# A change to a kernel

A Trainium2 kernel in Tile. Each change is traced through the code before it is run; then its result is given, and at the end why.

## The inputs

From the reference program:

~~~python
D_MODEL = 1024
BATCH = 1
SEQ = 2048
DEPTH = 1
DEC_BATCH = 8
DEC_SEQ = 16
PAST_LEN = 512
CHUNK = 64
D_MIX = 2 * D_MODEL
HEAD_DIM = 64
D_A = 3 * D_MIX // 8
H_A = D_A // HEAD_DIM
R_W = 64
R_A = 64
GN_EPS = 64e-5
D_B = 3 * D_MIX // 8
H_B = D_B // HEAD_DIM
N_GROUPS = 2
HPG = H_B // N_GROUPS
D_STATE = 128
CONV_W = 4
CONV_DIM = D_B + 2 * N_GROUPS * D_STATE
D_C = D_MIX - D_A - D_B
H_C = D_C // HEAD_DIM
SB_BLOCK = 128
W_SHIFT = 3 * D_A + R_W + R_A
O1 = W_SHIFT
O2 = O1 + D_A
O3 = O2 + D_B
O4 = O3 + CONV_DIM
O5 = O4 + H_B
O6 = O5 + D_C
O7 = O6 + D_C
O8 = O7 + D_C
N_IN = O8 + D_C
IN_SPLITS = (O1, O2, O3, O4, O5, O6, O7, O8)
kernel_name = 'hybrid_rwkv7_mamba2_stickbreaking_stream_step'
_first_inputs = setup_inputs
_narrow_inputs = setup_inputs
~~~

The reference program's inputs, by name, type and shape:

~~~text
x_prompt: float32 [1, 2048, 1024]
x_sample: float32 [8, 16, 1024]
state_rwkv: float32 [1, 8, 12, 64, 64]
state_rwkv_shift: float32 [1, 8, 1, 2432]
state_ssm: float32 [1, 8, 12, 64, 128]
state_conv: float32 [1, 8, 3, 1280]
cache_sb_k: float32 [1, 8, 8, 512, 64]
cache_sb_v: float32 [1, 8, 8, 512, 64]
norm_w: float32 [1, 1024]
w_in: float32 [1, 1024, 7308]
w_out: float32 [1, 2048, 1024]
rwkv_mu: float32 [1, 2432]
rwkv_w0: float32 [1, 768]
rwkv_w2: float32 [1, 64, 768]
rwkv_a0: float32 [1, 768]
rwkv_a2: float32 [1, 64, 768]
rwkv_k_k: float32 [1, 768]
rwkv_k_a: float32 [1, 768]
rwkv_r_k: float32 [1, 12, 64]
rwkv_ln_w: float32 [1, 768]
rwkv_ln_b: float32 [1, 768]
ssm_conv_w: float32 [1, 4, 1280]
ssm_conv_b: float32 [1, 1280]
ssm_dt_bias: float32 [1, 12]
ssm_A_log: float32 [1, 12]
ssm_D: float32 [1, 12]
ssm_norm_w: float32 [1, 768]
sb_q_norm_w: float32 [1, 64]
sb_k_norm_w: float32 [1, 64]
~~~

## The kernel

This version passes the check below. Parts that the changes do not touch are left out, as marked.

~~~python
import math
from contextlib import ExitStack
import concourse.bass as bass
import concourse.tile as tile
from concourse import mybir
F32 = mybir.dt.float32
F32R = mybir.dt.float32r
BF16 = mybir.dt.bfloat16
I32 = mybir.dt.int32
AF = mybir.ActivationFunctionType
ALU = mybir.AluOpType
AX = mybir.AxisListType
PSUM = bass.MemoryType.PSUM
DRAM = bass.MemoryType.DRAM
D = 1024
SEQ = 2048
NS = 8
LS = 16
PAST = 512
NTOK = SEQ + NS * LS
WSH = 2432
C_R, C_K, C_V, C_LO, C_G = 0, 768, 1536, 2304, 2432
C_Z, C_X, C_DT = 3200, 3968, 5248
C_Q, C_SK, C_SV, C_SG = 5260, 5772, 6284, 6796
KAPPA = math.exp(-0.5)
NEG = -1.0e30
V_MU, V_W0, V_A0, V_KK, V_KA, V_RK, V_LNW, V_LNB = 0, 19, 25, 31, 37, 43, 49, 55
V_CW, V_CB, V_NW, V_SNW, V_QW, V_N = 61, 101, 111, 119, 125, 126
class Unit:
    def __init__(self, g, c0, n):
        self.c0, self.n = c0, n
        self.np = max(0, min(n, g.np - c0))
        self.s = self.np < n
        self.ncp = self.np // 64
        self.nch = n // 64
        self.tag = "s" if self.np == 0 else ""
class Group:
    def __init__(self, p0, np_, sample, pieces, units):
        self.p0, self.np, self.s = p0, np_, sample
        self.n = np_ + (NS * LS if sample else 0)
        self.nt = self.n // 128
        self.tiles = [(128 * i, p0 + 128 * i if 128 * i < np_ else None) for i in range(self.nt)]
        cut = lambda sizes: [Unit(self, sum(sizes[:i]), m) for i, m in enumerate(sizes)]
        self.pieces, self.units = cut(pieces), cut(units)
        self.pn = max(pieces)
    def tok(self, c):
        return self.p0 + c if c < self.np else SEQ + c - self.np
    def segs(self, c0, n):
        r = []
        if c0 < self.np:
            r.append((c0, min(n, self.np - c0), self.tok(c0)))
        if c0 + n > self.np:
            a = max(c0, self.np)
            r.append((a, c0 + n - a, self.tok(a)))
        return r
GROUPS = [
    Group(0, 512, True, [320, 320], [256, 256, 128]),
    Group(512, 512, False, [512], [256, 256]),
    Group(1024, 512, False, [512], [256, 256]),
    Group(1536, 512, False, [512], [256, 256]),
]
UN = 256
def build(tc, nc, A, O):
    ctx = ExitStack()
    with ctx:
        _build(ctx, tc, nc, A, O)
def _build(ctx, tc, nc, A, O):
    V, S, G, T, Y = nc.vector, nc.scalar, nc.gpsimd, nc.tensor, nc.sync
    cp = ctx.enter_context(tc.tile_pool(name="const", bufs=1))
    ph = ExitStack()
    cp1 = ph.enter_context(tc.tile_pool(name="const1", bufs=1))
    pp = ph.enter_context(tc.tile_pool(name="psum", bufs=2, space=PSUM))
    dr = ctx.enter_context(tc.tile_pool(name="scratch", bufs=1, space=DRAM))
    def pd(cols=512):
        return pp.tile([128, 512], F32, name="pd", tag="pd", bufs=2)
    def pg():
        return pp.tile([128, 512], F32, name="pg", tag="pg", bufs=2)
    def pz():
        return pp.tile([128, 512], F32, name="pz", tag="pz", bufs=2)
    def py():
        return pp.tile([128, 512], F32, name="py", tag="py", bufs=2)
    def mm(out, lhsT, rhs, start=True, stop=True):
        T.matmul(out, lhsT, rhs, start=start, stop=stop, skip_group_check=True)
    def f32(ap):
        return ap.bitcast(F32)
    def const(shape, name, dt=F32, pool=cp1):
        return pool.tile(shape, dt, name=name)
    ident = const([128, 128], "ident", pool=cp)
    G.memset(ident, 1.0)
    G.affine_select(out=ident, in_=ident, pattern=[[-1, 128]], compare_op=ALU.is_equal, fill=0.0,
                    base=0, channel_multiplier=1)
    identb = const([128, 128], "identb", BF16, cp)
    V.tensor_copy(identb, ident)
    def trn(out, in_):
        k = in_.shape[0]
        T.transpose(out, in_, ident[0:k, 0:k])
    bd = const([128, 128], "bd")
    G.memset(bd, 1.0)
    bd3 = bd.rearrange("p (a b) -> p a b", b=16)
    G.affine_select(out=bd3, in_=bd3, pattern=[[-16, 8], [0, 16]], compare_op=ALU.is_ge, fill=0.0,
                    base=0, channel_multiplier=1)
    G.affine_select(out=bd3, in_=bd3, pattern=[[16, 8], [0, 16]], compare_op=ALU.is_ge, fill=0.0,
                    base=15, channel_multiplier=-1)
    tri = const([128, 128], "tri")
    G.memset(tri, 1.0)
    G.affine_select(out=tri, in_=tri, pattern=[[1, 128]], compare_op=ALU.is_ge, fill=0.0,
                    base=0, channel_multiplier=-1)
    tris = const([128, 128], "tris")
    G.memset(tris, 1.0)
    G.affine_select(out=tris, in_=tris, pattern=[[-1, 128]], compare_op=ALU.is_ge, fill=0.0,
                    base=-1, channel_multiplier=1)
# ... lines 112 to 148 left out
    G.memset(vrow, 0.0)
    def row(v0, n, ap):
        Y.dma_start(vrow[v0:v0 + n, :], ap)
    row(V_MU, 19, A["rwkv_mu"].rearrange("o (k c) -> (o k) c", c=128))
    for v0, nm in ((V_W0, "rwkv_w0"), (V_A0, "rwkv_a0"), (V_KK, "rwkv_k_k"), (V_KA, "rwkv_k_a"),
                   (V_LNW, "rwkv_ln_w"), (V_LNB, "rwkv_ln_b")):
        row(v0, 6, A[nm].rearrange("o (k c) -> (o k) c", c=128))
    row(V_RK, 6, A["rwkv_r_k"].rearrange("o (k h) d -> (o k) (h d)", h=2))
    row(V_CW, 40, A["ssm_conv_w"].rearrange("o i (k c) -> (o i k) c", c=128))
# ... lines 158 to 166 left out
    def vc(i):
        return vec[:, i:i + 1]
    vech = const([128, 128], "vech")
    V.tensor_scalar(vech, vec, 0.5, None, ALU.mult)
    kahn = const([128, 6], "kahn")
    V.tensor_scalar(kahn, vec[:, V_KA:V_KA + 6], -0.5, None, ALU.mult)
    kkn = const([128, 6], "kkn")
    V.tensor_scalar(kkn, vec[:, V_KK:V_KK + 6], -1.0, None, ALU.mult)
    def vh(i):
        return vech[:, i:i + 1]
# ... lines 177 to 184 left out
    S.activation(anb, anb, AF.Exp)
    V.tensor_scalar(anb, anb, -1.0, None, ALU.mult)
    dsk = const([128, 12], "dsk")
    Y.dma_start(dsk, A["ssm_D"].to_broadcast([128, 12]))
# ... lines 189 to 203 left out
    oT = O["dbg"] if "dbg" in O else dr.tile([16, 128, NTOK], F32, name="oT")
    qS = dr.tile([4, 128, 4, 2, 512], F32, name="qS")
    kS = dr.tile([4, 128, 4, 2, 512], F32, name="kS")
    qkS = [dr.tile([128, 4, 128], F32, name=f"qk{i}S") for i in range(2)]
    vS = dr.tile([NTOK, 512], F32, name="vS")
    acS = dr.tile([12, NTOK], F32, name="acS")
    gS = dr.tile([4, 128, NTOK], F32, name="gS")
    yS = dr.tile([NTOK, D], F32, name="yS")
    win = A["w_in"][0]
    wout = A["w_out"][0]
    xp = A["x_prompt"][0]
    xs = A["x_sample"].rearrange("b t d -> (b t) d")
    def xrows(p0):
        return xp[p0:p0 + 128, :] if p0 is not None else xs
    wp = ph.enter_context(tc.tile_pool(name="w", bufs=2))
    sp = ph.enter_context(tc.tile_pool(name="small", bufs=2))
    stg = tc.tile_pool(name="setup", bufs=1)
    with stg as st:
        a = st.tile([128, 2, 128], F32, name="a")
# ... lines 223 to 229 left out
        b = st.tile([120, 2, 128], F32, name="b")
# ... lines 231 to 237 left out
    def small_rsqrt(ss, n, scale, eps, tag):
        m = sp.tile([128, n], F32, name="rq_m", tag=tag + "m")
        y = sp.tile([128, n], F32, name="rq_y", tag=tag + "y")
        t = sp.tile([128, n], F32, name="rq_t", tag=tag + "t")
        V.tensor_scalar(m, ss, scale, eps, ALU.mult, ALU.add)
        V.tensor_scalar(y.bitcast(I32), m.bitcast(I32), -0.5, 1597463007.0, ALU.mult, ALU.add)
        for _ in range(3):
            V.tensor_tensor(t, y, y, ALU.mult)
            V.scalar_tensor_tensor(t, t, -0.5, m, ALU.mult, ALU.mult)
            V.scalar_tensor_tensor(y, t, 1.5, y, ALU.add, ALU.mult)
        return y
    def split(raw, hi, lo, eng_hi=None, eng_lo=None):
        (eng_hi or S.copy)(hi, raw)
        (eng_lo or V).tensor_tensor(lo, raw, f32(hi), ALU.subtract)
    def wtile(n):
        return [wp.tile([128, 536], F32 if nm == "wraw" else F32R, name=nm, tag=nm, bufs=4 if nm == "wraw" else 6)[:, 0:n]
                for nm in ("wraw", "whi", "wlo")]
    def tw(n):
        return wp.tile([128, 536], F32, name="tw", tag="tw", bufs=4)[:, 0:n]
    def wsplit(raw, hi, lo, eng):
        S.copy(hi, raw)
        eng.tensor_tensor(lo, raw, f32(hi), ALU.subtract)
        return hi, lo
    def wload(cols):
        res = []
        for half in range(2):
            raw, hi, lo = wtile(512)
            Y.dma_start(raw.rearrange("p (k c) -> p k c", c=128),
                        win[512 * half:512 * half + 512, cols:cols + 128].rearrange("(k p) c -> p k c", p=128))
            res.append([x.rearrange("p (k c) -> p k c", c=128) for x in wsplit(raw, hi, lo, G)])
        return res
# ... lines 269 to 281 left out
    def dense_t(h, w, c, n):
        hh, hl = h
        p = pd()
        for k in range(8):
            wh, wl = w[k // 4]
            mm(p[:, :n], wh[:, k % 4, :], hh[:, k, c:c + n], start=k == 0, stop=False)
            mm(p[:, :n], wh[:, k % 4, :], hl[:, k, c:c + n], start=False, stop=False)
            mm(p[:, :n], wl[:, k % 4, :], hh[:, k, c:c + n], start=False, stop=k == 7)
        return p
    def dense_n(h, w, c):
        hh, hl = h
        n, ws = w
        p = pd()
        for k in range(8):
            wh, wl = ws[k // 2]
            mm(p[:, :n], hh[:, k, c:c + 128], wh[:, k % 2, :], start=k == 0, stop=False)
            mm(p[:, :n], hh[:, k, c:c + 128], wl[:, k % 2, :], start=False, stop=False)
            mm(p[:, :n], hl[:, k, c:c + 128], wh[:, k % 2, :], start=False, stop=k == 7)
        return p
    def project_ab(t, nt, half, tiles, acc, xtile):
        n = 128 * nt
        cq = slice(512 * half, 512 * half + 512)
        ps = [acc() for _ in range(nt)]
# ... lines 305 to 323 left out
    def stage_h(g, hp):
        hh = hp.tile([128, 8, 640], F32R, name="hh", tag="hh")[:, :, 0:g.n]
        hl = hp.tile([128, 8, 640], F32R, name="hl", tag="hl")[:, :, 0:g.n]
        for b in range(0, g.nt, 2):
# ... lines 328 to 332 left out
            ss = sp.tile([128, 2, 2], F32, name="hss", tag="hss")
            for i, (c, p0) in enumerate(tl):
                for q in range(2):
                    x = tw(512) if q else wp.tile([128, 536], F32, name="wraw", tag="wraw", bufs=4)[:, 0:512]
# ... lines 337 to 339 left out
            s1 = sp.tile([128, 2], F32, name="hs1", tag="hs1")
# ... lines 341 to 352 left out
    def sb_piece(g, h, kind, j):
# ... lines 354 to 358 left out
        for b in range(0, g.nt, 2):
            tl = g.tiles[b:b + 2]
            nt = len(tl)
            raw = spool.tile([128, 2, 256], F32, name="sraw", tag="sraw", bufs=2)
# ... lines 363 to 368 left out
            if kind != "v":
                s4 = tw(256 * nt).rearrange("p (t d) -> p t d", d=64)
                G.tensor_tensor(s4, r4, r4, ALU.mult)
                ss = sp.tile([128, 8], F32, name="sss", tag="sss")
# ... lines 373 to 409 left out
    def sb_gate(g, h, j):
        w = wload(C_SG + 128 * j)
        for u in g.pieces:
            p = dense_t(h, w, u.c0, u.n)
            o = tw(u.n)
            silu2(o[:, :u.n], p[:, :u.n], u.n)
            for c, n, t in g.segs(u.c0, u.n):
                Y.dma_start(gS[j, :, t:t + n], o[:, c - u.c0:c - u.c0 + n])
    def silu2(out, p, n):
        s = tw(n)
        S.activation(s[:, :n], p, AF.Tanh, scale=0.5)
        V.scalar_tensor_tensor(out, s[:, :n], 1.0, p, ALU.add, ALU.mult)
    def w2load(pr):
        raw = wp.tile([128, 256], F32, name="w2l", bufs=1)
        hi = wp.tile([128, 256], F32R, name="w2h", bufs=1)
        lo = wp.tile([128, 256], F32R, name="w2o", bufs=1)
        for i, nm in enumerate(("rwkv_w2", "rwkv_a2")):
            Y.dma_start(raw[:, 128 * i:128 * i + 128],
                        A[nm][0, :, 128 * pr:128 * pr + 128].unsqueeze(0).to_broadcast([2, 64, 128]))
        return wsplit(raw, hi, lo, V)
# ... lines 430 to 445 left out
    NSCR = 2
    NCH = 10
    dA = [dr.tile([NCH * 8192 + 4096], F32, name=f"dA{i}") for i in range(NSCR)]
    dD = [[dr.tile([NCH * 8192 + 4096], F32, name=f"dD{i}{x}") for x in range(2)] for i in range(NSCR)]
    def diag_view(flat, c0, n, i):
        a = flat[8192 * c0 + 1040 * i:8192 * (c0 + n) + 1040 * i].rearrange("(b x) -> b x", x=4096)[:, 0:1024]
        return a.rearrange("b (s t) -> b s t", t=64)[:, :, 0:16]
    def chunk_view(flat, c0, n):
        return flat[8192 * c0:8192 * (c0 + n)].rearrange("(c p t) -> p c t", p=128, t=64)
    def rwkv_pre(g, h, pool):
        w = wload(C_LO)
        ws = pool.tile([128, g.n], F32R, name="ws", tag="ws", bufs=1)
        as_ = pool.tile([128, g.n], F32R, name="as", tag="as", bufs=1)
# ... lines 459 to 471 left out
    def rwkv_dense(g, h, pr, pool, nms, D):
        for nm in nms:
            c0 = {"k": C_K, "r": C_R, "v": C_V, "g": C_G}[nm]
            w = wload(c0 + 128 * pr)
            if nm == "v":
                full = pool.tile([128, g.n + 128], F32, name="usv", tag="usv", bufs=2)
# ... lines 478 to 481 left out
            else:
                D[nm] = o = pool.tile([128, g.n], F32, name="us" + nm, tag="us" + nm, bufs=2 if nm == "k" else 1)
# ... lines 484 to 490 left out
    def rwkv_prep(g, u, d, D, lo, pr, pool, NB, w2):
        n, np_, nch, ncp = u.n, u.np, u.nch, u.ncp
        ws, as_ = lo
        cu = slice(u.c0, u.c0 + n)
# ... lines 495 to 497 left out
        NT = 1 if g.s else 2
        def tmp(nm):
            return pool.tile([128, UN], F32, name=nm, tag=nm, bufs=NT)
# ... lines 501 to 506 left out
        r2 = sp.tile([128, 4], F32, name="r2", tag="r2")
        V.tensor_scalar(r2[:, 0:2 * nw], p[:, 0:2 * nw], 1e-24, None, ALU.max)
        V.reciprocal(r2[:, 0:2 * nw], r2[:, 0:2 * nw])
        rb = pool.tile([128, 2, 2, 64], F32, name="rb", tag="rb", bufs=NT)
# ... lines 511 to 531 left out
        EL = ELS = ELl = None
        if np_:
            EL = pool.tile([128, UN // 64, 65], F32, name="EL", tag="EL", bufs=NT)
            G.memset(EL[:, :, 0:1], 1.0)
            S.activation(EL[:, 0:ncp, 1:65], c[:, :np_].rearrange("p (c t) -> p c t", t=64), AF.Exp, scale=-KAPPA / 2)
            ELl = pool.tile([128, UN // 64], F32, name="ELl", tag="ELl", bufs=NB)
            G.tensor_copy(ELl[:, 0:ncp], EL[:, 0:ncp, 64])
        if u.s:
            ELS = pool.tile([128, 8, 17], F32, name="ELS", tag="ELS", bufs=1)
            G.memset(ELS[:, :, 0:1], 1.0)
            S.activation(ELS[:, :, 1:17], c[:, np_:n].rearrange("p (b t) -> p b t", t=16), AF.Exp, scale=-KAPPA / 2)
        EN = c
# ... lines 544 to 549 left out
        ST = pool.tile([128, nch, 2, 128], F32, name="ST", tag="ST" + u.tag, bufs=nb)
        BK = pool.tile([128, nch, 128], F32, name="BK", tag="BK", bufs=NT)
# ... lines 552 to 571 left out
        GB = pool.tile([128, nch, 128], F32, name="GB", tag="GB" + u.tag, bufs=nb)
# ... lines 573 to 585 left out
        BKn = pool.tile([128, nch, 128], F32, name="BKn", tag="BKn" + u.tag, bufs=nb)
        RV = pool.tile([128, nch, 2, 64], F32, name="RV", tag="RV" + u.tag, bufs=nb)
# ... lines 588 to 606 left out
        bo = pool.tile([128, n], F32, name="bo", tag="bo" + u.tag, bufs=nb)
        V.tensor_tensor(bo, p[:, :n], v_s, ALU.mult)
        d.update(EL=ELl, ELS=ELS, ST=ST, GB=GB, BKn=BKn, RV=RV, bo=bo)
    def rwkv_inv(g, uds, ix, pool):
# ... lines 611 to 615 left out
        P = 8 * n
        AT = pool.tile([P, 16, 16], F32, name="AT", tag="AT", bufs=nb)
        DN = pool.tile([P, 16, 16], F32, name="DN", tag="DN", bufs=nb)
        DX = pool.tile([P, 16, 16], F32, name="DX", tag="DX", bufs=nb)
# ... lines 620 to 624 left out
        for i in range(2, 16):
            pr_ = pool.tile([P, 15, 15], F32, name="fs", tag="fs", bufs=1)
# ... lines 627 to 633 left out
        for u, d in uds:
            Dt = pool.tile([128, u.nch, 64], F32, name="Dt", tag="Dt" + u.tag, bufs=1 if u.tag else 2)
# ... lines 636 to 639 left out
            Dn = pool.tile([128, u.nch, 64], F32, name="Dn", tag="Dn", bufs=2)
# ... lines 641 to 644 left out
    def rwkv_inv2(u, d, pool, NB):
# ... lines 646 to 649 left out
        U = Dn
# ... lines 651 to 656 left out
        Tt = pool.tile([128, nq, 64], F32, name="Tt", tag="Tt", bufs=NB)
        R = Dt
        for k in range(3):
# ... lines 660 to 665 left out
            R = Tt
        d["T"] = Tt
    def rwkv_chain(u, d, pr, pool, S0T, prv, nxt):
        ST, GB, BKn, RV, EL, ELS, Tt = (d[x] for x in ("ST", "GB", "BKn", "RV", "EL", "ELS", "T"))
        Ysb = pool.tile([128, UN // 128, 128], F32, name="Ysb", tag="Ysb", bufs=2)
# ... lines 671 to 675 left out
        if u.s:
            Sn = S0T
            SM = pool.tile([128, 4, 128], F32, name="SM", tag="s0r", bufs=1)
            G.memset(SM, 0.0)
        yp = None
        for c_ in range(u.nch):
# ... lines 682 to 700 left out
            Z = pool.tile([128, 64], F32, name="Z", tag="Z", bufs=3)
# ... lines 702 to 746 left out
    def rwkv_out(g, u, d, gate, pr, Ysb, pool):
# ... lines 748 to 750 left out
        mean = sp.tile([128, 6], F32, name="gmean", tag="gmean")
# ... lines 752 to 754 left out
        sq = pool.tile([128, UN // 128, 128], F32, name="ysq", tag="oo", bufs=1 if g.s else 2)
        s3 = sq[:, 0:nt, :].rearrange("p t (h v) -> p (t h) v", v=64)
        G.tensor_tensor(s3, y3, y3, ALU.mult)
        var = sp.tile([128, 6], F32, name="gvar", tag="gvar")
# ... lines 759 to 764 left out
        o = pool.tile([128, UN], F32, name="oo", tag="oo", bufs=1 if g.s else 2)
# ... lines 766 to 770 left out
    def rwkv_states_in(pr, pool):
        S0T = pool.tile([128, 8, 64], F32, name="S0T", tag="S0T", bufs=1)
        for q in range(2):
            raw = pool.tile([64, 4, 128], F32, name="s0r", tag="s0r", bufs=1)
            for b in range(4):
                Y.dma_start(raw[:, b, :].rearrange("v (h k) -> v h k", h=2),
                            A["state_rwkv"][0, 4 * q + b, 2 * pr:2 * pr + 2].rearrange("h v k -> v h k"))
            p = py()
            for b in range(4):
                trn(p[:, 64 * b:64 * b + 64], raw[:, b, :])
            S.copy(S0T[:, 4 * q:4 * q + 4, :], p[:, 0:256].rearrange("p (b v) -> p b v", v=64))
        return S0T
    def rwkv_states_out(pr, Sn, pool):
        for q in range(2):
            res = pool.tile([64, 4, 128], F32, name="s1r", tag="s0r", bufs=1)
            p = py()
            for b in range(4):
                trn(p[0:64, 128 * b:128 * b + 128], Sn[:, 4 * q + b, :])
            S.copy(res, p[0:64].rearrange("p (b k) -> p b k", k=128))
            for b in range(4):
                Y.dma_start(O["s_rwkv"][0, 4 * q + b, 2 * pr:2 * pr + 2].rearrange("h v k -> v h k"),
                            res[:, b, :].rearrange("v (h k) -> v h k", h=2))
    def stage_rwkv(g, h, pool, NB, fill, proj):
        lo = rwkv_pre(g, h, pool)
        ds = [[dict() for _ in g.units] for pr in range(6)]
        Ds = [dict() for pr in range(6)]
        def dense(pr, nms):
            if pr < 6:
                rwkv_dense(g, h, pr, pool, nms, Ds[pr])
        def project(pr):
            if pr < len(proj):
                project_ab(*proj[pr], lambda: wtile(512), pd, lambda: tw(512))
        us = [u for u in g.units if not u.s]
        smp = [(len(us), u) for u in g.units if u.s]
        todo = [(pr, k) for pr in range(6) for k in range(len(us))]
        w2 = {}
        def prep(i):
            if i < len(todo):
                pr, k = todo[i]
                if k == 0:
                    w2[pr] = w2load(pr)
                uds = [(us[k], ds[pr][k])]
                if k == len(us) - 1:
                    uds += [(u, ds[pr][j]) for j, u in smp]
                for u, d in uds:
                    rwkv_prep(g, u, d, Ds[pr], lo, pr, pool, NB, w2[pr])
                rwkv_inv(g, uds, pr % NSCR, pool)
        def inv2(i):
            if i < len(todo):
                pr, k = todo[i]
                rwkv_inv2(us[k], ds[pr][k], pool, NB)
# ... lines 822 to 856 left out
    def ssd_dt(g, pool):
        nt = g.nt
        x = dtv[:, 0:nt, :]
        e = pool.tile([128, 5, 12], F32, name="dte", tag="dte", bufs=1)
# ... lines 861 to 863 left out
        dt = pool.tile([128, 5, 12], F32, name="dt", tag="dt", bufs=1)
        V.tensor_tensor(dt[:, 0:nt], e[:, 0:nt], x, ALU.max)
        da = pool.tile([128, 5, 12], F32, name="da", tag="da", bufs=1)
# ... lines 867 to 869 left out
        for i, (c, p0) in enumerate(g.tiles):
            m = (tri, tris) if p0 is not None else (triS, trisS)
            mm(p4[:, i, 0, :], m[0], da[:, i, :])
            mm(p4[:, i, 1, :], m[1], da[:, i, :])
        acs = pool.tile([128, 5, 12], F32, name="acs", tag="acs", bufs=1)
        V.tensor_copy(acs[:, 0:nt], p4[:, :, 0, :])
        ex = pool.tile([128, 5, 2, 12], F32, name="ex", tag="ex", bufs=1)
        S.activation(ex[:, 0:nt], p4, AF.Exp)
        at = pool.tile([12, 640], F32, name="at", tag="at", bufs=1)
        for i0 in range(0, nt, 4):
            p = pg()
            m = min(4, nt - i0)
            for i in range(m):
                trn(p[0:12, 128 * i:128 * i + 128], acs[:, i0 + i, :])
# ... lines 884 to 887 left out
    def conv_block(g, u_, p, kb, pool, out):
        n, np_ = u_.n, u_.np
        u = pool.tile([128, g.pn + 27], F32, name="cu", tag="cu", bufs=2)
        t = pool.tile([128, g.pn], F32, name="ct", tag="ct", bufs=2)
        w = lambda i: vh(V_CW + 10 * i + kb)
        G.tensor_copy(u[:, 0:3], carC[:, kb, :])
        S.copy(u[:, 3:3 + np_], p[:, 0:np_])
# ... lines 895 to 908 left out
        s = pool.tile([128, g.pn], F32, name="cs", tag="cs", bufs=1 if g.s else 2)
        S.activation(s[:, :n], t[:, :n], AF.Tanh)
        V.scalar_tensor_tensor(out, s[:, :n], 1.0, t[:, :n], ALU.add, ALU.mult)
    def stage_ssd(g, h, pool):
        dt, acs, ex = ssd_dt(g, pool)
        ysb = pool.tile([128, g.nt, 768], F32, name="ysb", tag="ysb", bufs=1)
        for gr in range(2):
            xc = []
            for j in range(5):
                kb = (3 * gr + j) if j < 3 else (6 + gr if j == 3 else 8 + gr)
                w = wload(C_X + 128 * kb)
                o = pool.tile([128, g.n], F32, name=f"xc{j}", tag=f"xc{j}", bufs=1 if g.s else 2)
                for u in g.pieces:
                    p = dense_t(h, w, u.c0, u.n)
                    conv_block(g, u, p, kb, pool, o[:, u.c0:u.c0 + u.n])
                xc.append(o)
            for ti, (c, p0) in enumerate(g.tiles):
                ssd_tile(g, gr, c, p0, ti, xc, dt, acs, ex, ysb, pool)
        for j in range(3):
            w = wload_n([(C_Z + 256 * j, 256)])
            for ti, (c, p0) in enumerate(g.tiles):
                p = dense_n(h, w, c)
                z = pool.tile([128, 256], F32, name="zz", tag="zz", bufs=2)
                silu2(z, p[:, 0:256], 256)
                yy = ysb[:, ti, 256 * j:256 * j + 256]
                G.tensor_tensor(yy, yy, z, ALU.mult)
        for b in range(0, g.nt, 3):
            tl = g.tiles[b:b + 3]
            nt = len(tl)
            ss = sp.tile([128, 6], F32, name="nss", tag="nss")
            for i in range(nt):
                for gr in range(2):
                    jk = pool.tile([128, 384], F32, name="jk", tag="xe", bufs=2)
                    S.activation(jk, ysb[:, b + i, 384 * gr:384 * gr + 384], AF.Square,
                                 accum_out=ss[:, 2 * i + gr:2 * i + gr + 1])
            rs = small_rsqrt(ss[:, 0:2 * nt], 2 * nt, 0.25 / 384, 1e-5, "n")
            for i in range(nt):
                for gr in range(2):
                    yy = ysb[:, b + i, 384 * gr:384 * gr + 384]
                    V.tensor_scalar(yy, yy, rs[:, 2 * i + gr:2 * i + gr + 1], None, ALU.mult)
            for kb in range(6):
                p = pg()
                for i in range(nt):
                    trn(p[:, 128 * i:128 * i + 128], ysb[:, b + i, 128 * kb:128 * kb + 128])
                o = pool.tile([128, 384], F32, name="so", tag="so", bufs=2)
                S.activation(o[:, :128 * nt], p[:, :128 * nt], AF.Identity, scale=vh(V_SNW + kb))
                c0 = tl[0][0]
                for c, k, t in g.segs(c0, 128 * nt):
                    Y.dma_start(oT[6 + kb, :, t:t + k], o[:, c - c0:c - c0 + k])
    def ssd_tile(g, gr, c, p0, ti, xc, dt, acs, ex, ysb, pool):
        smp = p0 is None
        cs = slice(c, c + 128)
        hg = slice(6 * gr, 6 * gr + 6)
        tg = g.tok(c)
        def hv(x):
            return x.rearrange("p (h v) -> p h v", v=64)
# ... lines 965 to 967 left out
        xdt = pool.tile([128, 384], F32, name="xdt", tag="xdt", bufs=2)
        xD = pool.tile([128, 384], F32, name="xD", tag="xD", bufs=1 if g.s else 2)
        xe = pool.tile([128, 384], F32, name="xe", tag="xe", bufs=2)
        bc = lambda x: x.unsqueeze(2).to_broadcast([128, 6, 64])
        V.tensor_tensor(hv(xdt), hv(p[:, 0:384]), bc(dt[:, ti, hg]), ALU.mult)
        V.tensor_tensor(hv(xD), hv(p[:, 0:384]), bc(dsk[:, hg]), ALU.mult)
# ... lines 974 to 976 left out
        Bn = pool.tile([128, 128], F32, name="Bn", tag="Bn", bufs=2)
        S.copy(Bn, p[:, 0:128])
        mm(p[:, 128:256], xc[3][:, cs], xc[4][:, cs])
        sc = pool.tile([128, 128], F32, name="sc", tag="sc", bufs=2)
        V.tensor_tensor(sc, p[:, 128:256], triS if smp else tri, ALU.mult)
        ab = pool.tile([128, 6, 128], F32, name="ab", tag="ab", bufs=1 if g.s else 2)
        Y.dma_start(ab, acS[hg, tg:tg + 128].unsqueeze(0).to_broadcast([128, 6, 128]))
        M = pool.tile([128, 6, 128], F32, name="M", tag="M", bufs=1 if g.s else 2)
        for h in range(6):
            S.activation(M[:, h, :], ab[:, h, :], AF.Relu, bias=acs[:, ti, 6 * gr + h:6 * gr + h + 1], scale=-1.0)
        S.activation(M, M, AF.Exp, scale=-1.0)
# ... lines 988 to 992 left out
        if not smp:
            mm(yf[:, 0:384], xc[4][:, cs], Ssm[:, hg, :].rearrange("p h v -> p (h v)"))
            cd = sp.tile([128, 6], F32, name="cd", tag="cd")
# ... lines 996 to 1000 left out
        else:
            CM = pool.tile([128, 8, 128], F32, name="CM", tag="CM", bufs=1)
# ... lines 1003 to 1005 left out
            cd = sp.tile([128, 6, 8], F32, name="cdS", tag="cdS")
            S.activation(cd, ab.rearrange("p h (b t) -> p h b t", t=16)[:, :, :, 15], AF.Exp)
            for b in range(NS):
                raw = pool.tile([128, 3, 128], F32, name="s0", tag="s0", bufs=1)
# ... lines 1010 to 1013 left out
                s0 = pool.tile([128, 384], F32, name="s0T", tag="s0T", bufs=2)
                S.copy(s0, p[:, 0:384])
                mm(yf[:, 0:384], CM[:, b, :], s0, b == 0, b == 7)
                xm = pool.tile([128, 384], F32, name="xm", tag="xm", bufs=1)
                V.tensor_scalar(xm, xe, rm8[:, b:b + 1], None, ALU.mult)
                up = pz()
                mm(up[:, 0:384], Bn, xm)
# ... lines 1021 to 1025 left out
                s1 = pool.tile([128, 3, 128], F32, name="s1", tag="s1", bufs=1)
# ... lines 1027 to 1038 left out
    spool = ph.enter_context(tc.tile_pool(name="sb", bufs=1))
    hp = ph.enter_context(tc.tile_pool(name="h", bufs=1))
    def start(g):
        h = stage_h(g, hp)
        for j in range(2):
            sb_piece(g, h, "q", j)
        return h
    def keys(g, h):
        for kind in "kv":
            for j in range(2):
                sb_piece(g, h, kind, j)
    def proj_parts(g):
        r = []
        for half in range(2):
            for c, n, t in g.segs(0, g.n):
                r += [(t + 128 * i, min(2, n // 128 - i), half) for i in range(0, n // 128, 2)]
        return r
    nxt = [start(GROUPS[0])]
    keys(GROUPS[0], nxt[0])
    for gi, g in enumerate(GROUPS):
        h = nxt[0]
        last = gi + 1 == len(GROUPS)
        with tc.tile_pool(name=f"m{gi}", bufs=2) as pool:
            stage_ssd(g, h, pool)
        def gates(j0, j1):
            for j in range(j0, j1):
                sb_gate(g, h, j)
        def fill(i):
            if last:
                gates(2 * i, 2 * i + 2)
            elif i == 0:
                nxt[0] = start(GROUPS[gi + 1])
            else:
                keys(GROUPS[gi + 1], nxt[0])
        if not last:
            gates(0, 4)
        with tc.tile_pool(name=f"r{gi}", bufs=2) as pool:
            stage_rwkv(g, h, pool, 4, fill, proj_parts(GROUPS[gi - 1]) if gi else [])
    with tc.tile_pool(name="fin", bufs=1) as pool:
        r = pool.tile([64, 6, 128], F32, name="r")
# ... lines 1079 to 1085 left out
        s = pool.tile([128, 6, 128], F32, name="s")
# ... lines 1087 to 1094 left out
        u = pool.tile([128, 4, 128], F32, name="u")
# ... lines 1096 to 1103 left out
        w = pool.tile([128, 4, 128], F32, name="wv")
# ... lines 1105 to 1119 left out
    pp = ctx.enter_context(tc.tile_pool(name="psum2", bufs=1, space=PSUM))
    def psum2(tag, bufs):
        return lambda: pp.tile([128, 512], F32, name=tag, tag=tag, bufs=bufs)
    zt, pt, ot_, acct = psum2("zt", 3), psum2("pt", 2), psum2("ot", 1), psum2("acc", 2)
    kp = ctx.enter_context(tc.tile_pool(name="att", bufs=2))
    zeros = kp.tile([128, 528], F32, name="zeros", bufs=1)
    G.memset(zeros, 0.0)
    def sample_load(pool):
        QS = pool.tile([128, 4, 128], F32, name="QS")
        KS = pool.tile([128, 4, 128], F32, name="KS")
        oS = pool.tile([128, 4, 128], F32, name="oS")
        Y.dma_start(QS, qkS[0])
        Y.dma_start(KS, qkS[1])
        return QS, KS, oS
    def att_sample(b, pool, QS, KS, oS):
        kc = pool.tile([128, 4, 8, 64], F32, name="kc")
        vc_ = pool.tile([128, 4, 8, 64], F32, name="vc")
# ... lines 1137 to 1139 left out
        vn = pool.tile([16, 512], F32, name="vn")
        Y.dma_start(vn, vS[SEQ + 16 * b:SEQ + 16 * b + 16, :])
        kT = pool.tile([128, 4, 528], F32, name="kT")
# ... lines 1143 to 1148 left out
        qb = pool.tile([128, 4, 32], F32, name="qb")
# ... lines 1150 to 1154 left out
        for pr in range(4):
            mm(z[32 * pr:32 * pr + 32, 0:512], qb[:, pr, :], kT[:, pr, 0:512])
            mm(zn[32 * pr:32 * pr + 32, 0:16], qb[:, pr, :], kT[:, pr, 512:528], True, False)
        mm(zn[:, 0:16], identb, mskS, False, True)
        sg = pool.tile([128, 528], F32, name="sgS")
        ke = pool.tile([128, 528], F32, name="keS")
        I = pool.tile([128, 529], F32, name="IS")
# ... lines 1162 to 1172 left out
        aT = pool.tile([128, 5, 128], F32, name="aTS")
# ... lines 1174 to 1176 left out
        for h in range(8):
            oo = o[64 * (h % 2):64 * (h % 2) + 64, 16 * (h // 2):16 * (h // 2) + 16]
            for i in range(4):
                mm(oo, vc_[:, i, h, :], aT[:, i, 16 * h:16 * h + 16], i == 0, False)
            mm(oo, vn[:, 64 * h:64 * h + 64], aT[0:16, 4, 16 * h:16 * h + 16], False, True)
        V.tensor_copy(oS[:, :, 16 * b:16 * b + 16], o[:, 0:64].rearrange("p (a q) -> p a q", q=16))
    def gated(o, j, t, n, oh, ol):
        g = kp.tile([128, 512], F32, name="gy", tag="gy", bufs=2)[:, 0:n]
        Y.dma_start(g, gS[j, :, t:t + n])
        V.scalar_tensor_tensor(o, o, 0.5, g, ALU.mult, ALU.mult)
        if "dbg" in O:
            Y.dma_start(oT[12 + j, :, t:t + n], o)
        S.copy(oh, o)
        V.tensor_tensor(ol, o, f32(oh), ALU.subtract)
    def att_head(h, q0, oc):
# ... lines 1192 to 1194 left out
        K = [None] * nk
        qt = kp.tile([128, 512], F32R, name="qt", tag="qt", bufs=2)
        G.dma_start(qt, qS[pr, ro, q0 // 512].rearrange("p x t -> x p t"))
        for j in range(nk - 1, -1, -1):
            kk = kp.tile([128, 1024], F32R, name="kk", tag="kk", bufs=6)
            G.dma_start(kk, kS[pr, ro, j].rearrange("p x t -> p (x t)").unsqueeze(0).to_broadcast([2, 64, 1024]))
            vr = kp.tile([128, 4, 64], F32, name="vr", tag="vr", bufs=2)
            Y.dma_start(vr, vS[512 * j:512 * j + 512, 64 * h:64 * h + 64].rearrange("(i p) d -> p i d", p=128))
            vv = kp.tile([128, 4, 128], F32R, name="vv", tag="vv", bufs=6)
# ... lines 1204 to 1207 left out
        for sub in range(2):
            o = ot_()
            car = [None, None]
            first = True
            for j in range(nk - 1, -1, -1):
                kk, vv = K[j]
                diag = j == nk - 1
                nb = 2 * sub + 2 if diag else 4
                aH = kp.tile([128, 4, 256], F32R, name="aH", tag="aH", bufs=2)
                aL = kp.tile([128, 4, 256], F32R, name="aL", tag="aL", bufs=2)
                for t in range(2):
                    m = 128 * (2 * sub + t + 1) if diag else 512
                    qs = slice(128 * (2 * sub + t), 128 * (2 * sub + t) + 128)
                    z = zt()
                    mm(z[:, 0:m], qt[:, qs], kk[:, 0:m], True, False)
                    mm(z[:, 0:m], qt[:, qs], kk[:, 512:512 + m], False, not diag)
                    if diag:
                        mm(z[:, m - 128:m], identb, mskP, False, True)
                    sg = kp.tile([128, 512], F32, name="sg", tag="sg", bufs=4)
                    ke = kp.tile([128, 512], F32, name="ke", tag="ke", bufs=3)
                    I = kp.tile([128, 513], F32, name="I", tag="I", bufs=4)
# ... lines 1229 to 1238 left out
                    (V if t else G).tensor_tensor(sg[:, 0:m], sg[:, 0:m], I[:, 1:m + 1], ALU.mult)
                    ap = pt()
                    for i in range(m // 128):
                        trn(ap[:, 128 * i:128 * i + 128], sg[:, 128 * i:128 * i + 128])
                    a3 = ap[:, 0:m].rearrange("p (i q) -> p i q", q=128)
                    ts_ = slice(128 * t, 128 * t + 128)
                    S.copy(aH[:, 0:m // 128, ts_], a3)
                    V.tensor_tensor(aL[:, 0:m // 128, ts_], a3, f32(aH[:, 0:m // 128, ts_]), ALU.subtract)
                for i in range(nb):
                    half = diag and i == nb - 1
                    sl = slice(128, 256) if half else slice(0, 256)
                    last = j == 0 and i == nb - 1
                    mm(o[:, sl], vv[:, i, :], aH[:, i, sl], first, False)
                    mm(o[:, sl], vv[:, i, :], aL[:, i, sl], False, last)
                    first = False
            t_ = kp.tile([128, 256], F32, name="ot", tag="ot", bufs=2)
            oth = slice(64 - 64 * par, 128 - 64 * par)
            S.copy(t_[ro], o[oth, 0:256])
            V.tensor_tensor(oc[ro, 256 * sub:256 * sub + 256], o[ro, 0:256], t_[ro], ALU.add)
    def project_c(t, n, oh, ol):
        for i in range(n // 128):
            tk = slice(t + 128 * i, t + 128 * i + 128)
            dst = O["y_p"][0, tk] if t < SEQ else O["y_s"].rearrange("b t d -> (b t) d")
            for half in range(2):
                cq = slice(512 * half, 512 * half + 512)
                x = kp.tile([128, 512], F32, name="xr", tag="xr", bufs=2)
# ... lines 1265 to 1273 left out
    wch = kp.tile([128, 4, D], F32R, name="wch", bufs=1)
    wcl = kp.tile([128, 4, D], F32R, name="wcl", bufs=1)
    for k in range(4):
        for half in range(2):
            cq = slice(512 * half, 512 * half + 512)
            raw = kp.tile([128, 512], F32, name="wcr", tag="xr", bufs=2)
            Y.dma_start(raw, wout[1536 + 128 * k:1536 + 128 * k + 128, cq])
            wsplit(raw, wch[:, k, cq], wcl[:, k, cq], V)
    def att_stage(q0, before, fill):
        oh = kp.tile([128, 4, 512], F32R, name="och", tag="och", bufs=1)
        ol = kp.tile([128, 4, 512], F32R, name="ocl", tag="ocl", bufs=1)
        for h in range(8):
            if h % 2 == 0:
                oc = kp.tile([128, 512], F32, name="oc", tag="oc", bufs=2)
# ... lines 1288 to 1294 left out
    with tc.tile_pool(name="rest", bufs=1) as pool:
        tiles = lambda: [pool.tile([128, 512], F32 if nm == "pr" else F32R, name=nm, tag=nm, bufs=4)
                         for nm in ("pr", "ph", "pl")]
        xtile = lambda: pool.tile([128, 512], F32, name="px", tag="px", bufs=2)
        todo = proj_parts(GROUPS[-1])
        def fill(h):
            if h % 2 == 1 and todo:
                project_ab(*todo.pop(0), tiles, acct, xtile)
        before = att_stage(0, None, fill)
    with tc.tile_pool(name="attS", bufs=1) as pool:
        smp = sample_load(pool)
        before = att_stage(512, before, lambda h: att_sample(h, pool, *smp))
        oh = kp.tile([128, 4, 128], F32R, name="osh", bufs=1)
        ol = kp.tile([128, 4, 128], F32R, name="osl", bufs=1)
        for j in range(4):
            gated(smp[2][:, j, :], j, SEQ, 128, oh[:, j, :], ol[:, j, :])
        before = att_stage(1024, before, lambda h: project_c(SEQ, 128, oh, ol) if h == 0 else None)
    before = att_stage(1536, before, lambda h: None)
    project_c(*before)
_INS = ["x_prompt", "x_sample", "state_rwkv", "state_rwkv_shift", "state_ssm", "state_conv", "cache_sb_k", "cache_sb_v",
# ... lines 1315 to 1317 left out
_OUTS = [("y_p", (1, 2048, 1024)), ("y_s", (8, 16, 1024)), ("p_rwkv", (1, 1, 12, 64, 64)), ("p_shift", (1, 1, 1, 2432)),
# ... lines 1319 to 1322 left out
def kernel(**inputs):
# ... lines 1324 to 1330 left out
    for name in _INS:
        a = _np.ascontiguousarray(inputs[name])
        arrays[f"in_{name}"] = a
        A[name] = nc.dram_tensor(f"in_{name}", a.shape, _mybir.dt.from_np(a.dtype), kind="ExternalInput").ap()
    for name, shape in _OUTS:
        O[name] = nc.dram_tensor(f"out_{name}", shape, F32, kind="ExternalOutput").ap()
# ... lines 1337 to 1341 left out
~~~

## The check

Each version is built for the chip and then run in the instruction-level simulator with its race detector on. The run must end, and the outputs must be finite and agree with the reference within bounds. A version can fail by a data race, a semaphore race, a deadlock, NaN or inf, wrong values, a read of memory that it has not written, or a refusal by the build. The simulator fills memory that was never written with NaN and refuses most reads of bytes that still belong to an earlier tile. Tile gives a tile its slot at its first write; tiles of one tag take their slots in the order in which the code first writes them, while other ready work may be reordered; a deadlock over slots is found when the kernel is built. The race detector takes semaphore waits and drains, with what follows from them, as order. Queue order serves between TensorE's matmuls and transposes, except in the row-tile case below; on another engine it does not order a compute instruction's write after an earlier compute instruction's read, whatever the distance. It also counts as data races, when nothing orders them, two engines on one PSUM bank and 32-partition quadrant, reads included; two matmuls from different row tiles of one tiling mode into one bank and quadrant; and two Pool instructions in which different Q7 cores both read or both write the same 16 partitions, the cores being counted from each operand's start partition. A wait on an engine's compute instruction covers its earlier compute instructions. Most reads of SBUF or PSUM bytes last written under another tensor's name are refused, padding included.

## Change 1, to the kernel above

~~~diff
--- before.py
+++ after.py
@@ -60,12 +60,216 @@
     Group(1536, 512, False, [512], [256, 256]),
 ]
 UN = 256
+class Plan:
+    START = {"T": 0.0, "S": 0.17, "V": 0.06, "G": 0.1}
+    COL = {"T": 1 / 2030, "S": 1 / 1400, "V": 1 / 960, "G": 1 / 420}
+    LAG = {"T": 0.25, "S": 0.2, "V": 0.1, "G": 0.15, "Y": 0.0}
+    def __init__(self, tc):
+        self.tc, self.on, self.ops, self.masks = tc, False, [], {}
+        self.report = None
+    def engine(self, e, eng):
+        plan = self
+        class Engine:
+            def __getattr__(self, nm):
+                f = getattr(eng, nm)
+                def call(*a, **k):
+                    return plan.take(e, nm, f, a, k) if plan.on else f(*a, **k)
+                setattr(self, nm, call)
+                return call
+        return Engine()
+    def take(self, e, nm, f, a, k):
+        outs = [k[x] for x in ("out", "accum_out") if k.get(x) is not None]
+        ins = [x for y, x in k.items() if y not in ("out", "accum_out") and hasattr(x, "tensor")]
+        aps = [x for x in a if hasattr(x, "tensor")]
+        if "out" not in k:
+            outs.append(aps.pop(0))
+        self.ops.append((e, nm, f, a, k, outs, ins + aps))
+    def region(self, ap):
+        pat, off = ap.ap, ap.offset
+        dram = ap.space == DRAM
+        if not dram:
+            ps = ap.tensor.stride_p if hasattr(ap.tensor, "stride_p") else math.prod(ap.tensor.shape[1:])
+            p0, n = off // ps, pat[0][1]
+            off, pat = off % ps, pat[1:]
+        else:
+            p0, n = 0, 1
+        key = (dram, off, tuple((s, c) for s, c in pat))
+        if key not in self.masks:
+            spans = {off: 1}
+            m = 0
+            idx = [off]
+            run = 1
+            pat = [(s, c) for s, c in pat if s and c > 1]
+            if pat and pat[-1][0] == 1:
+                run, pat = pat[-1][1], pat[:-1]
+            for s, c in pat:
+                idx = [i + s * j for i in idx for j in range(c)]
+            u = 16 if dram else 1
+            for i in idx:
+                lo, hi = i // u, (i + run - 1) // u
+                m |= ((1 << (hi - lo + 1)) - 1) << lo
+            self.masks[key] = m
+        return ap.name, p0, p0 + n, self.masks[key]
+    def cost(self, e, nm, a, k, outs, ins):
+        if e == "T":
+            n = math.prod(outs[0].shape[1:])
+            if nm == "transpose":
+                return n / 1200 + 0.0
+            return n * (1 if ins[0].dtype in (F32R, BF16) else 4) / 2030 * (0.5 if 0 else 1)
+        n = max(math.prod(x.shape[1:]) for x in outs + ins)
+        return self.START[e] + n * self.COL[e]
+    @staticmethod
+    def dma(out, in_):
+        n = math.prod(out.shape) * 4
+        return n, min(out.ap[-1][1] if out.ap[-1][0] == 1 else 1, in_.ap[-1][1] if in_.ap[-1][0] == 1 else 1) * 4
+    def emit(self):
+        self.on = False
+        ops, N = self.ops, len(self.ops)
+        self.ops = []
+        preds = [set() for _ in range(N)]
+        acc = {}
+        rings, tiles, touched = {}, {}, {}
+        written = set(o.name for op in ops for o in op[5])
+        fresh = [[] for _ in range(N)]
+        for i, (e, nm, f, a, k, outs, ins) in enumerate(ops):
+            for w, aps in ((False, ins), (True, outs)):
+                for ap in aps:
+                    t = ap.tensor
+                    name = ap.name
+                    tag = getattr(t, "tag", None)
+                    if tag is not None and ap.space != DRAM:
+                        if name not in tiles:
+                            tiles[name] = (tag, t.tag_meta.bufs)
+                            touched[name] = set()
+                            if name not in self.old:
+                                fresh[i].append(name)
+                        touched[name].add(i)
+                    if name not in written:
+                        continue
+                    r = self.region(ap)
+                    l = acc.setdefault(name, [])
+                    keep = []
+                    for x in l:
+                        j, p0, p1, m, w2 = x
+                        if (w or w2) and p0 < r[2] and r[1] < p1 and m & r[3] and j != i:
+                            preds[i].add(j)
+                            if w and r[1] <= p0 and p1 <= r[2] and m & ~r[3] == 0:
+                                continue
+                        keep.append(x)
+                    keep.append((i, r[1], r[2], r[3], w))
+                    acc[name] = keep
+        cost = [self.cost(*op[:2], *op[3:]) if op[0] != "Y" else 0.05 for op in ops]
+        succ = [[] for _ in range(N)]
+        for i, ps in enumerate(preds):
+            for j in ps:
+                succ[j].append(i)
+        eng = [op[0] for op in ops]
+        lag = lambda j, i: 0.0 if eng[i] == eng[j] and eng[i] != "Y" else self.LAG[eng[j]]
+        full = [cost[i] if eng[i] != "Y" else 2.3 for i in range(N)]
+        level = [0.0] * N
+        for i in range(N - 1, -1, -1):
+            level[i] = full[i] + max((level[j] + lag(i, j) for j in succ[i]), default=0.0)
+        order = {}
+        for i in range(N):
+            for x in fresh[i]:
+                order.setdefault(tiles[x][0], []).append(x)
+        free, nexts, left = {}, {}, {x: len(s) for x, s in touched.items()}
+        for tag, xs in order.items():
+            n = max(b for t, b in tiles.values() if t == tag)
+            held = sum(1 for x, (t, b) in tiles.items() if t == tag and x in self.old)
+            free[tag] = [(0.0, None)] * (n - held)
+            nexts[tag] = 0
+        prio = self.prio(level, N)
+        todo = [len(p) for p in preds]
+        ready = [0.0] * N
+        clock = dict.fromkeys("TSVGY", 0.0)
+        hw = dmac = 0.0
+        lists = {e: [] for e in "TSVGY"}
+        for i in range(N):
+            if not todo[i]:
+                lists[eng[i]].append(i)
+        end, start, last, seq = [0.0] * N, [0.0] * N, {}, []
+        after = {}
+        while len(seq) < N:
+            best = None
+            for e, l in lists.items():
+                c = clock[e]
+                for i in l:
+                    t = ready[i]
+                    ok = True
+                    for x in fresh[i]:
+                        tag = tiles[x][0]
+                        if order[tag][nexts[tag]] != x or not free[tag]:
+                            ok = False
+                            break
+                        t = max(t, min(free[tag])[0] if False else free[tag][0][0])
+                    if not ok:
+                        continue
+                    t = max(t, c)
+                    kx = (t, prio[i])
+                    if best is None or kx < best[0]:
+                        best = (kx, i)
+            assert best, "no instruction can go on"
+            (t, _), i = best
+            e = eng[i]
+            lists[e].remove(i)
+            after[i] = []
+            for x in fresh[i]:
+                tag = tiles[x][0]
+                _, old = free[tag].pop(0)
+                nexts[tag] += 1
+                if old is not None:
+                    after[i] += touched[old]
+            start[i] = t
+            if e == "Y":
+                clock[e] = t + cost[i]
+                n, run = self.dma(ops[i][5][0], ops[i][6][0])
+                hw = max(hw, t + 0.05) + 0.46
+                dmac = max(dmac, hw + 0.65) + max(0.055, n * (2 if run < 512 else 1) / 360e3)
+                end[i] = dmac + self.DONE
+            else:
+                clock[e] = end[i] = t + cost[i]
+            seq.append(i)
+            for j in succ[i]:
+                todo[j] -= 1
+                ready[j] = max(ready[j], end[i] + lag(i, j))
+                if not todo[j]:
+                    lists[eng[j]].append(j)
+            for ap in {x.name for x in ops[i][5] + ops[i][6]}:
+                if ap in left:
+                    left[ap] -= 1
+                    if not left[ap]:
+                        tag = tiles[ap][0]
+                        if tag in free:
+                            free[tag].append((max(end[j] + self.LAG[eng[j]] for j in touched[ap]), ap))
+                            free[tag].sort(key=lambda x: x[0])
+        self.old |= set(tiles)
+        if self.report:
+            self.report(ops, preds, start, end, clock, cost)
+        ins, prev = {}, {}
+        for i in seq:
+            e, nm, f, a, k = ops[i][:5]
+            r = f(*a, **k).ins
+            if e in prev:
+                self.tc.add_manual_dep(r, prev[e], NOSYNC, reason="order of the engine")
+            for j in after[i]:
+                if eng[j] != e:
+                    self.tc.add_manual_dep(r, ins[j], NOSYNC, reason="order of the buffers")
+            ins[i] = prev[e] = r.name
+        return max(clock.values())
+    old = set()
+    DONE = 1.3
+    @staticmethod
+    def prio(level, N):
+        return [(-x, i) for i, x in enumerate(level)]
+NOSYNC = mybir.DependencyInfo(mybir.DependencyClass.NoSync, mybir.DependencyReason.DATA)
 def build(tc, nc, A, O):
     ctx = ExitStack()
     with ctx:
         _build(ctx, tc, nc, A, O)
 def _build(ctx, tc, nc, A, O):
-    V, S, G, T, Y = nc.vector, nc.scalar, nc.gpsimd, nc.tensor, nc.sync
+    plan = Plan(tc)
+    V, S, G, T, Y = (plan.engine(e, x) for e, x in zip("VSGTY", (nc.vector, nc.scalar, nc.gpsimd, nc.tensor, nc.sync)))
     cp = ctx.enter_context(tc.tile_pool(name="const", bufs=1))
     ph = ExitStack()
     cp1 = ph.enter_context(tc.tile_pool(name="const1", bufs=1))
@@ -1053,6 +1257,7 @@
             for c, n, t in g.segs(0, g.n):
                 r += [(t + 128 * i, min(2, n // 128 - i), half) for i in range(0, n // 128, 2)]
         return r
+    plan.on = True
     nxt = [start(GROUPS[0])]
     keys(GROUPS[0], nxt[0])
     for gi, g in enumerate(GROUPS):
@@ -1060,6 +1265,8 @@
         last = gi + 1 == len(GROUPS)
         with tc.tile_pool(name=f"m{gi}", bufs=2) as pool:
             stage_ssd(g, h, pool)
+            plan.emit()
+            plan.on = True
         def gates(j0, j1):
             for j in range(j0, j1):
                 sb_gate(g, h, j)
@@ -1074,6 +1281,8 @@
             gates(0, 4)
         with tc.tile_pool(name=f"r{gi}", bufs=2) as pool:
             stage_rwkv(g, h, pool, 4, fill, proj_parts(GROUPS[gi - 1]) if gi else [])
+            plan.emit()
+            plan.on = not last
     with tc.tile_pool(name="fin", bufs=1) as pool:
         r = pool.tile([64, 6, 128], F32, name="r")
         for q in range(2):
~~~

### Trace

**Step 1. The hunks in order.**
- Hunk 1 adds `class Plan`. It wraps the five engines, records calls while `plan.on`, computes its own predecessors (`region`, `preds`), runs a list scheduler (`clock`, `free`, `nexts`, `fresh`, `after`), then replays the calls in the order `seq`. Each replay gets `NOSYNC` edges by `add_manual_dep`. It adds no buffer, semaphore or tag.
- In the same hunk, `_build`: `V, S, G, T, Y` become the wrappers.
- Hunk 2 sets `plan.on = True` before `start(GROUPS[0])`.
- Hunk 3 calls `plan.emit()` and sets `plan.on` again after `stage_ssd`, inside the pool `m{gi}`.
- Hunk 4 does the same after `stage_rwkv`, with `plan.on = not last`.

**Step 2. Recorded operands.** In `take`, the first positional operand with a `tensor` is the output unless `out` is a keyword; `accum_out` is added. For `mm` it is `out`, then `lhsT`, `rhs`. For `S.activation(jk, ysb..., AF.Square, accum_out=ss...)` the outputs are `accum_out` and `jk`, and the input is `ysb`. For `V.tensor_scalar(xm, xe, rm8[:, b:b + 1], None, ALU.mult)` the pointer scalar counts as an input. The printed calls are recorded correctly; the attributes `tag`, `tag_meta.bufs` and `stride_p` belong to the builder and cannot be checked here.

**Step 3. Does `preds` lose a dependency when an old access is dropped?** An entry is skipped only under `if w and r[1] <= p0 and p1 <= r[2] and m & ~r[3] == 0`, so the new write covers it and depends on it. Any later conflict with the dropped entry also conflicts with the covering write. Transitivity holds. Two reads of the same bytes get no edge, and none is needed for values.

**Step 4. PSUM bits.** `preds` works by column mask, not by bank. The Trainium skill's PSUM page says a matmul with `first_mm` clears the bits of the whole bank on its quadrants. So a group still open in one column range could be broken by a start in another range of that bank, if the plan puts it in between. In `dense_t`, every matmul writes the same `p[:, :n]`, so write-after-write keeps that group whole. `rwkv_chain` and part of `ssd_tile` are left out, so whether two groups share a bank there cannot be settled.

**Step 5. Slots in the plan.** Which instruction is held until a buffer is free? The lines are:
`if name not in tiles:` ... `if name not in self.old:` `fresh[i].append(name)`.
So only the first instruction in program order that touches a tile carries the tile in `fresh`. The slot test is `for x in fresh[i]:` with `if order[tag][nexts[tag]] != x or not free[tag]: ok = False`. An instruction with an empty `fresh` is tested only against `preds`.

Question: does every other access to the tile depend on that first one? It does only when the masks overlap. A second writer of other columns has no edge to the first writer and no slot test.

**Step 6. A concrete case.** The end of `stage_ssd`:
`p = pg()`
`trn(p[:, 128 * i:128 * i + 128], ysb[:, b + i, 128 * kb:128 * kb + 128])`.
For group 0, `g.nt` is 5, so the first `b` is 0 with `nt = 3`. Each `kb` from 0 to 5 takes one `pg` tile, tag "pg", `bufs=2`. The columns are 0..127, 128..255 and 256..383, so the masks are disjoint. Transposes `i = 1` and `i = 2` have as predecessors only the writers of `ysb`; their `fresh` is empty.

The scaling `V.tensor_scalar(yy, yy, rs[...])` goes by `i`, then `gr`, on 384 columns. In the model each costs 0.06 + 384/960 = 0.46. Level order is in the same direction or tied, with ties broken by index.

Trip by hand, calling a transpose kb.i, with both `pg` slots free at the start:
- Rows i = 0 become ready: 0.0 takes a slot, 1.0 takes the other. 2.0 finds `free["pg"]` empty and is blocked; 3.0, 4.0 and 5.0 also fail the `order` test.
- Row i = 1, gr 0 is scaled: 0.1, 1.1 and also 2.1 are ready. 2.1 has no slot test, so T may take it at its clock. After gr 1, so may 3.1, 4.1 and 5.1.
- Only after row i = 2 do 0.2 and 1.2 become ready, then the S activation that reads tile 0. Only then does `left` reach zero and a slot come back for 2.0.

If V handles the rows in another order, the same happens with `i = 2` in place of `i = 1`. If all rows are ready at once, 2.1 is ready at T's clock while 2.0 must wait for S (0.17 + 384/1400 = 0.44, plus lag 0.2). The choice is by `kx = (t, prio[i])`, so the smaller `t` wins and 2.1 goes ahead, as do 4.1 and 5.1 at 0.11 each unless other ready T work fills the time.

**Step 7. What the replay does with it.** The replay issues T in `seq` and chains it: `self.tc.add_manual_dep(r, prev[e], NOSYNC, reason="order of the engine")`. So in the built kernel 2.1 is the first write of the third `pg` tile, and it takes the slot there. That slot must come from tile 0 or tile 1. Tile 0 is released only after all its accessors, among them 0.2 on T, which the chain puts after 2.1. Then 2.1 waits for tile 0's release, the release waits for 0.2, and 0.2 waits in the chain behind 2.1: a cycle.

In the all-ready order, 4.1 needs the slot of tile 2 or 3 while 2.0 and 3.0 stand behind it in the chain; that closes the cycle one lap later. The `after` edges do not help: they are attached only to the instruction with `fresh`, here 2.0.

**Step 8. Is it a single place?** No. `ssd_dt` has `trn(p[0:12, 128 * i:...], acs[:, i0 + i, :])` on "pg", and `rwkv_states_in` has `trn(p[:, 64 * b:...], raw[:, b, :])` on "py". On SBUF, `EL` is written first by `G.memset(EL[:, :, 0:1], 1.0)` and separately by `S.activation(EL[:, 0:ncp, 1:65], ...)`; the S write is ungated. Every such tile on a tight tag is open to the same inversion.

**Step 9. Old tiles.** `hh` has one buffer. In the `r0` batch `held` is 1 and `free` is empty, and it refills when `left` reaches zero for the old tile. That accounting is sound for the gated first write.

**Step 10. Weighing.** Missing ordering of values is not shown by the printed lines; the bit hazard of step 4 stays open. The slot inversion follows from printed lines, already occurs in the first batch's ending for group 0, and is fixed into the engine order by the added edges. Tile looks for slots while building, so it would be met before any simulated value. The forecast is a deadlock over the "pg" slots, or over a similar multi-writer tile, found at build.

Verdict before the run: it deadlocks (chance of passing: 14 in 100).

### Result

The version deadlocked.

~~~text
DeadlockException: Deadlock detected!
Tile wraw_286 (needed by I-1048, InstDMACopy from kernel.py::252) is waiting for a slot of tag 'wraw' (without tag= or offset=, a tile's tag is its name) of pool 'w' (bufs=4); all of that tag's slots are held by wraw_228, wraw_232, wraw_249, wraw_253.
Tile cu_795 (needed by I-1054, InstTensorCopy from kernel.py::252) is waiting for a slot of tag 'cu' (without tag= or offset=, a tile's tag is its name) of pool 'm0' (bufs=2); all of that tag's slots are held by cu_535, cu_599.
Tile w2l_4826 (needed by I-6187, InstDMACopy from kernel.py::252) is waiting for a slot of tag 'w2l' (without tag= or offset=, a tile's tag is its name) of pool 'w' (bufs=1); all of that tag's slots are held by w2l_4555.
If the tiles on a line above must be live at the same time, raise bufs= for their tag or give some of them another tag.
  line 1546, in kernel: with _tile.TileContext(nc) as tc:
~~~

## Trying a fix

Step 5 found this fault. The message names other tags than step 6: `cu_795` waits behind `cu_535` and `cu_599`, where only the memset-like `G.tensor_copy(u[:, 0:3], ...)` is gated, not `S.copy(u[:, 3:3 + np_], ...)`. `wraw_286` and `w2l_4826` are likely stuck behind such chained work.

~~~diff
--- before.py
+++ after.py
@@ -130,4 +130,5 @@
         acc = {}
         rings, tiles, touched = {}, {}, {}
+        first, bank = {}, {}
         written = set(o.name for op in ops for o in op[5])
         fresh = [[] for _ in range(N)]
@@ -145,4 +146,8 @@
                                 fresh[i].append(name)
                         touched[name].add(i)
+                        preds[i] |= {first.setdefault(name, i)} - {i}
+                        if w and e == "T" and ap.space == PSUM:
+                            preds[i] |= {bank.get(name, i)} - {i}
+                            bank[name] = i
                     if name not in written:
                         continue
~~~

Every access now follows the tile's gated first access, so `seq` opens tiles of a tag in program order and within its slots. The edge through `bank` keeps TensorE writes to one PSUM tile in program order, which closes step 4's bit hazard. All new edges point forward and add no buffer. Left-out lines, a program order that exceeds a tag's slots, and the effect of the `NOSYNC` edges on real waits remain risks, so the odds are about even. Chance of passing: 55 in 100.

The patched version passed the check.

The run confirms that the gate closes the deadlock; the patched version was not run on a chip. The patch cures the fault and keeps the plan. Its `bank` edges were not tested alone. They add order, as do first-access edges on old tiles, so the plan loses some freedom among independent accesses. The message does not tell whether `w2l_4826` waits through the ungated second DMA of `w2load` or only behind other stuck work.

## Why change 1 failed

A plan that fixes engine order must hold every access that could be a tile's first issued write until the tile has a slot. This comes from Tile's rule that a tile gets its slot at its first write, and from the mask test `m & r[3]`, which gives disjoint columns no edge. In `w2load` the DMA of columns 128 to 255 is exposed in the same way, with `bufs=1`. Before the change no added edges forced an engine order.

On a chip. The build stops while the instructions are being ordered, so no program exists and nothing reaches a chip.

The trace in hindsight. The forecast was right: a deadlock over slots at build. Steps 5 and 7 decided it and hold. The costs in step 6 recount to 0.46, 0.44 and 0.11. The message does not report the `pg` case traced in steps 6 and 7, which shares the mechanism. Step 8's list misses `cu` and `w2l`, though both are printed. The patched version gates `pg`, `py` and `EL` through `first`. Step 4's doubt about groups sharing a bank rests on left-out lines. The first run stopped in the build, and the patched version also orders TensorE writes within a PSUM tile, so neither run settles whether the hazard was there.

To carry over. When a change adds a scheduler that fixes engine order and models tile slots, check that every access to a tile, including writes to columns disjoint from the first write, is held behind the instruction that claims the slot.
